# A change to a kernel

A Trainium2 kernel in raw Bass. Each change is traced through the code before it is run; then its result is given, and at the end why.

## The inputs

From the reference program:

~~~python
D_MODEL = 1024
BATCH = 1
SEQ = 512
DEPTH = 1
DEC_BATCH = 8
DEC_SEQ = 1
PAST_LEN = 2048
PAGE_SIZE = 128
HEAD_DIM = 64
N_HEADS = D_MODEL // HEAD_DIM
N_KV = 4
HPG = N_HEADS // N_KV
CMP_STRIDE = 16
CMP_BLOCK = 2 * CMP_STRIDE
CMP_HIDDEN = HEAD_DIM
SEL_BLOCK = 64
N_SELECT = 16
WINDOW = 512
Q_BLOCK = 128
S5_WIDTH = D_MODEL // 2
S5_CH = 16
S5_GROUPS = S5_WIDTH // S5_CH
S5_STATE = 64
D_FF = 4 * D_MODEL
D_Q = N_HEADS * HEAD_DIM
D_KV = N_KV * HEAD_DIM
D_IN = D_Q + 6 * D_KV + 3 * N_HEADS + S5_WIDTH + 2 * D_MODEL
SPLITS = [D_Q, D_Q + 6 * D_KV, D_Q + 6 * D_KV + 3 * N_HEADS, D_Q + 6 * D_KV + 3 * N_HEADS + S5_WIDTH]
EPS = 1e-6
NEG = -1e30
FORCE = 1e4
WIN_CACHE = min(WINDOW, PAST_LEN)
N_PAGES = PAST_LEN // PAGE_SIZE
N_PHYS = DEC_BATCH * N_PAGES + max(1, (DEC_BATCH * N_PAGES) // 4)
kernel_name = 'nsa_s5_gated_hybrid_step'
~~~

The reference program's inputs, by name, type and shape:

~~~text
x_prompt: float32 [1, 512, 1024]
x_sample: float32 [8, 1, 1024]
cache_kv_cmp: float32 [160, 128, 2, 4, 64]
cache_kv_slc: float32 [160, 128, 2, 4, 64]
state_kv_win: float32 [8, 512, 2, 4, 64]
state_s5: float32 [8, 32, 64, 2]
page_table: int32 [8, 16]
norm_mix_pre: float32 [1024]
norm_mix_post: float32 [1024]
norm_mlp_pre: float32 [1024]
norm_mlp_post: float32 [1024]
w_in: float32 [1024, 5168]
cmp_pe_k: float32 [32, 64]
cmp_w1_k: float32 [32, 64, 64]
cmp_w2_k: float32 [64, 64]
cmp_pe_v: float32 [32, 64]
cmp_w1_v: float32 [32, 64, 64]
cmp_w2_v: float32 [64, 64]
s5_a_re: float32 [32, 64]
s5_a_im: float32 [32, 64]
s5_log_dt: float32 [32]
s5_b_re: float32 [32, 64, 16]
s5_b_im: float32 [32, 64, 16]
s5_c_re: float32 [32, 16, 64]
s5_c_im: float32 [32, 16, 64]
s5_d: float32 [512]
s5_w_glu: float32 [512, 512]
s5_b_glu: float32 [512]
w_branch_nsa: float32 [1024, 1024]
w_branch_s5: float32 [512, 1024]
w_out: float32 [1024, 1024]
w_mlp_up: float32 [1024, 4096]
w_mlp_down: float32 [4096, 1024]
~~~

## The kernel

This version passes the check below. Parts that the changes do not touch are left out, as marked.

~~~python
from contextlib import ExitStack
import numpy as np
import concourse.bass as bass
from concourse import mybir
ALU = mybir.AluOpType
ACT = mybir.ActivationFunctionType
AX = mybir.AxisListType.X
F32 = mybir.dt.float32
BF16 = mybir.dt.bfloat16
I32 = mybir.dt.int32
P = 128
D = 1024
KD = D // P
T = 512
TT = T // P
NB = 8
NT = T + NB
HALF = NT // 2
PAGE = 128
N_PAGES = 16
N_PHYS = 160
NG, HPG, DH = 4, 4, 64
NH = NG * HPG
KVW = 2 * NG * DH
STRIDE = 16
NCH = N_PAGES * PAGE // STRIDE
NC = NCH - 1
NCP = T // STRIDE - 1
SELB = 64
NSEL = 33
TOPK = 16
WIN = 512
G5, N5, C5 = 32, 64, 16
NST = G5 // 2
FF = 4096
KF = FF // P
EPS = 1e-6
NEG = -1e30
FORCE = 1e4
C_KV = 1024
C_GN = C_KV + 3 * KVW
C_U = C_GN + 3 * NH
C_GM = C_U + 512
TWO_PI = 2.0 * np.pi
RND = 12582912.0
SLOT = 4096
NS = 3
CO_ID = 0
CO_MASK = CO_ID + P
CO_CMASK = CO_MASK + P
CO_ROWV = CO_CMASK + TT * NCP
CO_HSUM = CO_ROWV + TT
CO_HSUMT = CO_HSUM + 32
CO_BM = CO_HSUMT + P
CO_BMT = CO_BM + NB
CO_HM = CO_BMT + P
CO_ROW = CO_HM + NH
CO_GM16 = CO_ROW + 2
CO_PG = CO_GM16 + 4 * NB
CO_N = CO_PG + 4
# ... lines 61 to 81 left out
MLP_SEQ = [("up", 0), ("up", 1), ("down", 0), ("up", 2), ("down", 1), ("up", 3), ("down", 2), ("down", 3)]
SU = [(kind, 0, x) for x in range(4) for kind in ("ga", "gb", "na", "s5")] + [("out", 0, x) for x in range(4)]
W_OUT, W_UP = 16, 20
SU += [(kind, c, x) for kind, c in MLP_SEQ for x in range(4)]
W_END = len(SU) - 4
# ... lines 87 to 105 left out
PLAN = stream_plan()
SLAB = {(k, a): n for n, (k, a, _, _) in enumerate(PLAN)}
def landed_counts(who):
    counts, total = [], [0] * NS
    for n, entry in enumerate(PLAN):
        total[n % NS] += 16 * entry[2 + who]
        counts.append(total[n % NS])
    return counts
LANDED = [landed_counts(0), landed_counts(1)]
# ... lines 115 to 133 left out
HEAD_UNITS, REST_UNITS = projection_units()
UNITS = HEAD_UNITS + REST_UNITS
N_UNITS_A = len(UNITS)
SLOT_AFTER = (4, 10, 13, 17, 19, 24, 27, 29, 32, 36, 39, 40, 41, 42, 44)
def output_order():
    at = {}
    for q in range(4):
        i = 4 * q
        at[i + 3] = [(i, 0), (i, 1), (i + 1, 0)]
        at[i + 4] = [(i + 1, 1), (i + 2, 0)]
        at[i + 5] = [(i + 2, 1), (i + 3, 0)]
        at[i + 6] = [(i + 3, 1)]
    return at
Y_AT = output_order()
N_SLOTS = NST + 3
KV_TILES = [(c, m) for c in range(3) for m in range(4)]
def build(nc, a):
    with ExitStack() as ctx:
        def sb(name, shape, dt=F32):
            return ctx.enter_context(nc.sbuf_tensor(name, shape, dt))
        def sem(name):
            return ctx.enter_context(nc.semaphore(name))
# ... lines 156 to 159 left out
        hT = sb("hT", [P, KD, NT])
        QO = sb("QO", [P, 2 * KD * NT])
        KVU = sb("KVU", [P, 12 * NT])
        kvs = sb("kvs", [NB, 3 * KVW])
        R = sb("R", [P, 17920])
# ... lines 165 to 173 left out
        def tiny(n):
            used[0] += n
            assert used[0] <= 1696
            return small[:, used[0] - n:used[0]]
        gT = tiny(2 * KD).rearrange("p (w k) -> p w k", w=2)
# ... lines 179 to 185 left out
        epsb = tiny(1)
# ... lines 187 to 199 left out
        pmx = tiny(4)
        PS = ctx.enter_context(nc.psum_tensor("PS", [P, 8, 512], F32))
# ... lines 202 to 223 left out
        yg_ready = sem("yg_ready")
        ssq_ready = sem("ssq_ready")
        root_ready = sem("root_ready")
        xn_ready = sem("xn_ready")
        xnt_full = sem("xnt_full")
        xnt_free = sem("xnt_free")
        pair_full = sem("pair_full")
        pair_free = sem("pair_free")
        ldt_ready = sem("ldt_ready")
        ang_ready = sem("ang_ready")
        trig_ready = sem("trig_ready")
        unit_ready = sem("unit_ready")
        bb_ready = sem("bb_ready")
# ... lines 237 to 299 left out
        x1_ready = sem("x1_ready")
# ... lines 301 to 309 left out
        yt_full = sem("yt_full")
# ... lines 311 to 324 left out
        BBT = R[:, 0:4096].rearrange("p (r i c) -> p r i c", r=2, i=NST)
        CCT = R[:, 4096:8192].rearrange("p (r i c) -> p r i c", r=2, i=NST)
        BBP = R[:, 8192:12288].rearrange("p (r i c) -> p r i c", r=2, i=NST)
        CCP = R[:, 12288:16384].rearrange("p (r i c) -> p r i c", r=2, i=NST)
        TAB = R[:, 8192:16384].rearrange("p (s r i t) -> p s r i t", s=2, r=2, i=4)
        WK = R[:, 16384:16896]
        STS = QO[:, KD * NT:KD * NT + 256].rearrange("p (c r) -> p c r", r=2)
        STP = QO[0:NST, KD * NT + 256:KD * NT + 512].rearrange("p (c r) -> p c r", r=2)
# ... lines 333 to 340 left out
        UPB = [(WK[:, 160 + 32 * k:176 + 32 * k], WK[:, 176 + 32 * k:192 + 32 * k]) for k in range(5)]
        EXT = (PS[:, 6, :], QO[:, 1040:1552])
        BAS = KVU[:, 4 * NT:4 * NT + 2048].rearrange("p (r i t) -> p r i t", r=2, i=NST)
        BAK = R[:, 16896:17920].rearrange("p (r i t) -> p r i t", r=2, i=NST // 2)
# ... lines 345 to 347 left out
        BU_BANK = (4, 5, 7)
# ... lines 349 to 351 left out
        XT = QO[:, KD * NT:KD * NT + 4096].rearrange("p (s c) -> p s c", s=8)
        w1c = R[:, 0:4096].rearrange("p (k c) -> p k c", k=2)[:, :, 0:1024].rearrange("p k (s h) -> p k s h", s=8)
        w2 = R[:, 1024:1152]
        SH = R[:, 3680:4192]
        PRE = R[:, 4192:4704]
        GEL = R[:, 4704:5216]
# ... lines 358 to 360 left out
        ROWST = R[:, 9824:9824 + 6144].rearrange("p (w c) -> p w c", w=3)
        QP = R[:, 9824:10336].rearrange("p (q b c) -> p q b c", q=2, b=NB)
        SA = R[:, 11872:13921]
        SW = R[:, 13921:14434]
        SC = R[:, 14434:14563]
        IMP = R[0:32, 14564:14697]
        SSEL = R[0:32, 14700:14733]
        SELX = R[:, 14740:14773]
        GH = R[:, 14780:14828]
        CMPA = R[0:32, 14828:15917].rearrange("p (j i) -> p j i", j=NSEL)
        CMPB = R[0:32, 1536:2625].rearrange("p (j i) -> p j i", j=NSEL)
        TIE = R[0:32, 2625:3714].rearrange("p (j i) -> p j i", j=NSEL)
        PTA = R[:, 1536:4096].rearrange("p (g c) -> p g c", c=P)
        PTN = R[0:NB, 4096:4352].rearrange("p (r c) -> p r c", r=2)
        PTC = R[:, 4352:4480]
        PNB = R[:, 4480:4496].rearrange("p (r b) -> p r b", r=2)
        OD = R[:, 4496:5008].rearrange("p (x d) -> p x d", d=DH)
        OS = R[:, 5008:5136].rearrange("p (b d) -> p b d", d=DH)
        KCZ = R[:, 16672:16796].rearrange("p (q j n) -> p q j n", q=2, j=2)
        PP = R[:, 9824:11872].rearrange("p (s r c) -> p s r c", s=2, r=2)
        PTP = R[:, 11872:13920].rearrange("p (s k c) -> p s k c", s=2, k=2)
        VZ = R[:, 0:1024].rearrange("p (g h d) -> p g h d", g=NG, h=HPG)
        PTPC = [R[:, c:c + 512].rearrange("p (g c) -> p g c", g=NG) for c in (14784, 15296, 15808, 1024)]
        PCF = R[:, 5216:5216 + TT * NH * 32].rearrange("p (t h n) -> p t h n", t=TT, h=NH)
        PCP = PCF[:, :, :, 0:NCP]
        sgl = R[:, 0:4 * NT].rearrange("p (k t) -> p k t", t=NT)
        RES = [KVU[:, 2 * NT * j:2 * NT * j + 2 * NT].rearrange("p (s t) -> p s t", s=2) for j in range(4)]
        mT = R[:, 14 * NT:22 * NT].rearrange("p (k t) -> p k t", t=NT)
        zo = R[:, 0:8 * NT].rearrange("p (k t) -> p k t", t=NT)
        TO = R[:, 4160:7280].rearrange("p (i k t) -> p i k t", i=3, k=4)
        TU = R[:, 2080:3640].rearrange("p (i k t) -> p i k t", i=3, k=2)
        ytm = KVU[:, 0:5 * D].rearrange("p (t d) -> p t d", d=D)
        x1 = QO[:, 0:5 * D].rearrange("p (t d) -> p t d", d=D)
# ... lines 394 to 396 left out
        F = R[:, 0:2 * KD * NT].rearrange("p (s k t) -> p s k t", s=2, k=KD)
        TF = R[:, 8320:11440].rearrange("p (i k t) -> p i k t", i=3, k=4)
        TH = R[:, 11440:14560].rearrange("p (i k t) -> p i k t", i=3, k=4)
        WSB = [R[:, 14560:16608], QO[:, 0:2048], QO[:, 5 * D:7 * D]]
        CXB = [[R[:, c:c + HALF] for c in (16608, 16868, 17128, 17388)],
# ... lines 402 to 404 left out
        def weight_sums(w):
            ws = WSB[0 if w % 2 == 0 else 1 if w < W_OUT else 2].rearrange("p (i k c) -> p i k c", i=4, k=4)
            return [ws[:, j, 0:2] if SU[w][0] == "s5" else ws[:, j] for j in range(4)]
        def unit_work(w):
            return CXB[0 if w % 2 == 0 else 1 if w < W_OUT else 2 if w < W_UP else 3]
# ... lines 410 to 412 left out
        def unit_blocks(w):
            kind, c, x = SU[w]
            lo, hi = slice(0, HALF), slice(HALF, NT)
            if w < W_OUT:
                dst = RES[("ga", "gb", "na", "s5").index(kind)]
                return dst[:, 0, lo], dst[:, 0, hi], dst[:, 1, lo], dst[:, 1, hi]
            dst = zo if kind == "out" else F[:, c % 2] if kind == "up" else yacc
            return dst[:, 2 * x, lo], dst[:, 2 * x, hi], dst[:, 2 * x + 1, lo], dst[:, 2 * x + 1, hi]
        YT_AFTER = {W_OUT + 1: (0, (0, 1)), W_OUT + 2: (0, (2, 3)), W_OUT + 3: (0, (6, 7)),
                    W_END + 1: (1, (0, 1)), W_END + 2: (1, (2, 3)), W_END + 3: (1, (6, 7))}
        YT_INSIDE = {W_OUT + 3: (0, (4, 5)), W_END + 3: (1, (4, 5))}
        NONE = (0, ())
        YT_BASE = (W_OUT, W_END)
        def yt_tiles(table, w):
            g, tiles = table.get(w, NONE)
            return [(g, m) for m in tiles]
        BANK_USES = []
# ... lines 430 to 434 left out
        BANK_AT = {use: i for i, use in enumerate(BANK_USES)}
        def bank_of(*use):
            return PS[:, BANK_AT[use] % 8, :]
        def product_of(w, i):
            return bank_of("p", w, i)[:, 0:HALF]
        def unit_weights(w):
            kind, c, x = SU[w]
            if w < W_OUT:
                n = SLAB[("gate" if kind in ("ga", "gb") else "branch", (x,))]
                at, nk = {"ga": (0, 8), "gb": (2048, 8), "na": (0, 8), "s5": (2048, 4)}[kind]
                S, c0 = slab(n)[:, at:at + 256 * nk].rearrange("p (k c) -> p k c", k=nk), 0
            else:
                n, nk = SLAB[(kind, (x // 2,) if kind == "out" else (c, x // 2))], KD
                S, c0 = slab(n).rearrange("p (k c) -> p k c", k=KD), 2 * P * (x % 2)
            lo, hi = slice(0, nk // 2), slice(nk // 2, nk)
            return (n, S[:, lo, c0:c0 + P], S[:, hi, c0:c0 + P], S[:, lo, c0 + P:c0 + 2 * P],
                    S[:, hi, c0 + P:c0 + 2 * P])
        def adds_up(w):
            return SU[w][0] == "down" and SU[w][1] > 0
        def slab(n):
            return stream[:, n % NS, :]
        def slab_page(arg, x, keys):
            b = 2 * (x // 4) + arg[1] if keys else 4 * arg[1] + x // 4
            return b * N_PAGES + 4 * arg[0] + x % 4
        def wait_slab(eng, n):
            if PLAN[n][2]:
                eng.wait_ge(slab_in[n % NS], LANDED[0][n])
            if PLAN[n][3]:
                eng.wait_ge(rows_in[n % NS], LANDED[1][n])
        def pair(u):
            return PS[:, 2 * (u % 2):2 * (u % 2) + 2, :]
        def halves(ap):
            return ap.rearrange("p (h t) -> p h t", h=2)
        UA = N_UNITS_A
        U_GLU = UA
        CB = [NB] + list(range(NB))
        CW = [(0, NB, 0, kind) for kind in range(2)]
        CW += [(1 + b, b, half, kind) for b in range(NB) for half in range(2) for kind in range(2)]
        KR = [(q, 2 * jj + bh, p) for q in range(5) for bh in range(2) for p in range(2) for jj in range(4)]
        TASKS = [(t, p, h, r, 2 if t < 2 else 1) for t in range(TT) for p in range(2)
                 for h in range(0, HPG, 2 if t < 2 else 1) for r in range(2)]
        NTK = len(TASKS)
        R_SE, R_IMP, R_SEL, R_SA = 9, 14, 30, 73
        R_CS = [34 + 10 * t for t in range(TT)]
        R_CE = [r + 5 for r in R_CS]
        PT_BANK = (5, 6, 7, 5, 6, 7, 5, 6, 7, 5)
        V_STEPS = [(kind, bh, q) for bh in range(2) for kind, q in
                   [("own", 0), ("win", 0)] + [("page", q) for q in range(4)]]
        V_AT = {1 + 4 * i: step for i, step in enumerate(V_STEPS)}
        def softmaxes(n):
            nx = TASKS[n][4]
            return [(nx * j + x, x, j, 256 * x) for x in range(nx) for j in range(2)]
        def score_block(n, j, c0):
            t = TASKS[n][0]
            return PS[:, 2 * (n % 2) + j, c0:c0 + P * (t + 1)]
        def scale_probs(eng, n, i, x, j, c0):
            t, p, h, r, nx = TASKS[n]
            col = 3 * ((2 * p + j) * HPG + h + x) + 1 + r
            k = 4 * (n % 2) + i
            S = PP[:, n % 2, j, c0:c0 + P * (t + 1)]
            return eng.tensor_scalar(S, S, ainv[:, k:k + 1], gtm[:, t, col:col + 1], ALU.mult, ALU.mult)
        def blocks(n, ap, w):
            if TASKS[n][4] == 1:
                return ap[:, 0:w].unsqueeze(1)
            return ap.rearrange("p (x c) -> p x c", x=2)[:, :, 0:w]
        def out_block(n):
            t, p, h, r, nx = TASKS[n]
            return oT[:, 4 * p + h:4 * p + h + nx, P * t:P * t + P]
        block = ctx.enter_context(nc.Block())
        @block.sync
        def _(sp):
# ... lines 506 to 513 left out
            def small_loads():
                for dst, name in ((s5d, "s5_d"), (bglu, "s5_b_glu")):
                    sp.dma_start(dst[:, :], a[name].rearrange("(k p) -> p k", p=P),
                                 allow_slow_non_contiguous=True).then_inc(vec_in, 16)
                sp.dma_start(pages[:, :], a["page_table"].rearrange("b (o n) -> o (b n)", o=1).to_broadcast(
                    [P, NB * N_PAGES])).then_inc(pages_in, 16)
            def state_load():
                sp.wait_ge(xn_ready, TT + 1)
                sp.dma_start(st0, a["state_s5"].rearrange("b (i g) n r -> (b i) (g n r)", g=2)).then_inc(h0_in, 16)
            wq = a["w_in"].rearrange("(k p) c -> p k c", p=P)
            slc = a["cache_kv_slc"].rearrange("n t k g d -> n t (k g d)")
            def compression_weights():
                sp.wait_ge(bu_full, 10)
                for k, kv in enumerate("kv"):
                    w1 = a[f"cmp_w1_{kv}"].rearrange("(f q s) (e i) h -> f q i (s e) h", f=2, q=4, e=2)
                    pe_ = a[f"cmp_pe_{kv}"].rearrange("(f q s) (e i) -> q i f (s e)", f=2, q=4, e=2)
                    for q in range(4):
                        for f in range(2):
                            col = 64 * (f ^ k)
                            sp.dma_start(w1c[32 * q:32 * q + 32, k, :, col:col + 64], w1[f, q]).then_inc(w1_in, 16)
                            sp.dma_start(peT[32 * q:32 * q + 32, k, f], pe_[q, :, f],
                                         allow_slow_non_contiguous=True).then_inc(w1_in, 16)
                    for half in range(2):
                        sp.dma_start(w2[64 * k:64 * k + 64, 64 * half:64 * half + 64],
                                     a[f"cmp_w2_{kv}"]).then_inc(w1_in, 16)
            for n, (kind, arg, count, _) in enumerate(PLAN):
# ... lines 540 to 545 left out
                S = slab(n)
                done = slab_in[n % NS]
                if kind == "win":
                    c0, w = arg
                    sp.dma_start(S[:, 0:KD * w].rearrange("p (k c) -> p k c", c=w),
                                 wq[:, :, c0:c0 + w]).then_inc(done, 16)
                    if n == 1:
                        small_loads()
                    if n == 2:
                        state_load()
                elif kind == "q":
                    dst = S.rearrange("p (k h j d) -> p k h j d", k=KD, h=HPG, j=2)
                    for j in range(2):
                        for h in range(HPG):
                            c0 = ((2 * arg[0] + j) * HPG + h) * DH
                            sp.dma_start(dst[:, :, h, j, :], wq[:, :, c0:c0 + DH]).then_inc(done, 16)
                elif kind == "cmp":
                    for s_ in kv_store:
                        sp.wait_ge(s_, 16)
                    for q in range(4):
                        sp.dma_start(S[32 * q:32 * q + 32, 0:2048], a["kv_cmp_prompt"].rearrange(
                            "o (n q s) k g d -> q (o n) (s k g d)", q=4, s=4)[q]).then_inc(done, 16)
                elif kind == "winrows":
                    kv, bh = arg
                    dst = S.rearrange("p (b g c) -> p b g c", b=4, g=4)
                    for b4 in range(4):
                        src = a["state_kv_win"][4 * bh + b4 if kv else 2 * b4 + bh].rearrange("(g t) k x d -> t k g (x d)", t=P)[:, kv]
                        sp.dma_start(dst[:, b4], src).then_inc(done, 16)
                elif kind in ("kpage", "vpage"):
                    sp.wait_ge(pages_in, 16)
                    kv = int(kind == "vpage")
                    dst = S.rearrange("p (x c) -> p x c", x=16)
                    for x in range(0, 16, 1 + (kind == "kpage")):
                        at = slab_page(arg, x, kind == "kpage")
                        v = sp.value_load(pages[0:1, at:at + 1], min_val=0, max_val=N_PHYS - 1)
                        sp.dma_start(dst[:, x, :], slc[bass.DynSlice(v, 1)].rearrange("o t c -> (o t) c")
                                     [:, 256 * kv:256 * kv + 256]).then_inc(done, 16)
                elif kind == "glu":
                    sp.dma_start(S[:, 0:2048].rearrange("p (k c) -> p k c", k=4),
                                 a["s5_w_glu"].rearrange("(k p) c -> p k c", p=P)).then_inc(done, 16)
                elif kind == "gate":
                    dst = S.rearrange("p (w k c) -> p w k c", w=2, c=2 * P)
                    for w in range(2):
                        c0 = C_GM + w * D + 2 * P * arg[0]
                        sp.dma_start(dst[:, w], wq[:, :, c0:c0 + 2 * P]).then_inc(done, 16)
                elif kind == "branch":
                    c0 = 2 * P * arg[0]
                    dst = S[:, 0:2048].rearrange("p (k c) -> p k c", c=2 * P)
                    wn = a["w_branch_nsa"].rearrange("(q j h d) c -> q j d h c", q=2, j=2, h=HPG)
                    for q in range(2):
                        for j in range(2):
                            sp.dma_start(dst[64 * j:64 * j + 64, 4 * q:4 * q + 4, :],
                                         wn[q, j][:, :, c0:c0 + 2 * P]).then_inc(done, 16)
                    sp.dma_start(S[:, 2048:3072].rearrange("p (k c) -> p k c", c=2 * P),
                                 a["w_branch_s5"].rearrange("(k p) c -> p k c", p=P)[:, :, c0:c0 + 2 * P]
                                 ).then_inc(done, 16)
                elif kind == "out":
                    sp.dma_start(S.rearrange("p (k c) -> p k c", c=512),
                                 a["w_out"].rearrange("(k p) c -> p k c", p=P)[:, :, 512 * arg[0]:512 * arg[0] + 512]
                                 ).then_inc(done, 16)
                elif kind == "up":
                    sp.dma_start(S.rearrange("p (k c) -> p k c", c=512),
                                 a["w_mlp_up"].rearrange("(k p) c -> p k c", p=P)
                                 [:, :, D * arg[0] + 512 * arg[1]:D * arg[0] + 512 * arg[1] + 512]).then_inc(done, 16)
                elif kind == "down":
                    sp.dma_start(S.rearrange("p (k c) -> p k c", c=512),
                                 a["w_mlp_down"].rearrange("(k p) c -> p k c", p=P)
                                 [:, KD * arg[0]:KD * arg[0] + KD, 512 * arg[1]:512 * arg[1] + 512]).then_inc(done, 16)
        ROWS = [P] * TT + [NB]
        N_PAR = 3
        NORM_UNITS = [(t, half) for t in range(5) for half in range(2)]
        @block.gpsimd
        def _(pool):
            n_ch = [0]
            def link(ins):
                n_ch[0] += 1
                ins.then_inc(pool_ch, 1)
                pool.wait_ge(pool_ch, n_ch[0])
            nc.gpsimd.memset(R[:, 8192:12288], 0.0).then_inc(zero_ready, 1)
            nc.gpsimd.memset(R[:, 12288:16384], 0.0).then_inc(zero_ready, 1)
            for r, name in enumerate(("s5_b_re", "s5_b_im")):
                for g in range(2):
                    pool.dma_start(bld[64 * g:64 * g + 64, r, :, :], a[name].rearrange("(i g) n c -> g n i c", g=2)[g],
                                   allow_slow_non_contiguous=True).then_inc(bld_in, 16)
            pool.wait_ge(unit_ready, 1)
            def extend(out_r, out_i, in_r, in_i, u_r, u_i, wk):
                nc.gpsimd.tensor_tensor(out_r, in_r, u_r, ALU.mult)
                link(nc.gpsimd.tensor_tensor(wk, in_i, u_i, ALU.mult))
                link(nc.gpsimd.tensor_tensor(out_r, out_r, wk, ALU.subtract))
                nc.gpsimd.tensor_tensor(out_i, in_r, u_i, ALU.mult)
                link(nc.gpsimd.tensor_tensor(wk, in_i, u_r, ALU.mult))
                link(nc.gpsimd.tensor_tensor(out_i, out_i, wk, ALU.add))
            def square(to, of):
                (vr, vi), (xr, xi) = to, of
                nc.gpsimd.tensor_tensor(tp0, xi, xi, ALU.mult)
                link(nc.gpsimd.tensor_tensor(tp1, xr, xi, ALU.mult))
                link(nc.gpsimd.tensor_tensor(vr, xr, xr, ALU.mult))
                nc.gpsimd.tensor_tensor(vr, vr, tp0, ALU.subtract)
                link(nc.gpsimd.tensor_tensor(vi, tp1, tp1, ALU.add))
# ... lines 645 to 676 left out
            for n, (kind, arg, _, count) in enumerate(PLAN):
# ... lines 678 to 680 left out
                if kind == "cmp":
                    b, half = arg
                    for c in range(2):
                        pool.indirect_dma_start(
                            slab(n)[:, 2048 * c:2048 * c + 2048], None, cmp_rows, bass.IndirectOffsetOnAxis(
                                ap=row_cmp[:, 4 * b + 2 * half + c:4 * b + 2 * half + c + 1], axis=0)).then_inc(rows_in[n % NS], 16)
                    continue
                dst = slab(n).rearrange("p (x c) -> p x c", x=16)
# ... lines 689 to 707 left out
            G = nc.gpsimd.tensor_tensor
# ... lines 709 to 729 left out
        def _(act):
            n_ch = [0]
            def link(ins):
                n_ch[0] += 1
                ins.then_inc(act_ch, 1)
                act.wait_ge(act_ch, n_ch[0])
            def root(c0, c1, rows):
                return nc.scalar.activation(ssq[0:rows, c0:c1], ssq[0:rows, c0:c1], ACT.Sqrt, scale=1.0 / D,
                                            bias=epsb[0:rows, :])
            def rms(src, junk_, ready):
                for t, r in enumerate(ROWS):
                    ready(t)
                    link(nc.scalar.activation(junk_[0:r, :], src[0:r, t, :], ACT.Square,
                                              accum_out=ssq[0:r, t:t + 1]))
                    root(t, t + 1, r).then_inc(root_ready, 1)
            for k, name in enumerate(("s5_a_re", "s5_a_im")):
                act.dma_start(nat[:, k, :], a[name].rearrange("(i g) n -> i (g n)", g=2)).then_inc(par_in, 16)
            act.dma_start(ldt2, a["s5_log_dt"].rearrange("(i g) -> i g", g=2)).then_inc(par_in, 16)
            act.wait_ge(par_ready, 1)
            nc.scalar.activation(dt, ldt, ACT.Exp).then_inc(ldt_ready, 1)
            act.wait_ge(eps_ready, 1)
            rms(xtm, junk, lambda t: act.wait_ge(x_in[t], 16))
            act.wait_ge(ang_ready, 1)
            nc.scalar.activation(mag, mag, ACT.Exp)
            nc.scalar.activation(sn, ang2, ACT.Sin)
            nc.scalar.activation(sh, ang2, ACT.Sin, scale=0.5).then_inc(trig_ready, 1)
            act.wait_ge(zero_ready, 2)
            for r, name in enumerate(("s5_c_re", "s5_c_im")):
# ... lines 758 to 764 left out
            for u, unit in enumerate(UNITS):
# ... lines 766 to 790 left out
                elif kind == "tr":
# ... lines 792 to 801 left out
                    nc.scalar.activation(dst, pr[:, 0, :].rearrange("p (t c) -> p t c", t=TT),
                                         ACT.Copy).then_inc(pair_free, 1)
                    act.wait_ge(pair_free, u + 1)
                    name = ("kv_cmp_prompt", "kv_slc_prompt", "kv_win_prompt")[c]
# ... lines 806 to 847 left out
            def xt_evac(r, w):
                act.wait_ge(xt_full, r + 1)
                if r >= 8:
                    act.wait_ge(xt_used, r - 7)
                bank = 6 + r % 2
                nc.scalar.activation(XT[:, r % 8, 0:w], PS[:, bank, 0:w], ACT.Copy).then_inc(xt_ready, 1)
            def gelu(k, b):
                w = 4 * (NC if b < NB else NCP)
                act.wait_ge(pre_ready, k + 1)
                if k:
                    act.wait_ge(l2_full, k)
                nc.scalar.activation(GEL[:, 0:w], PRE[:, 0:w], ACT.Gelu_apprx_tanh).then_inc(gelu_ready, 1)
# ... lines 860 to 898 left out
            for n in range(NTK + 3):
# ... lines 900 to 909 left out
                if 2 <= n <= NTK + 1:
# ... lines 911 to 915 left out
                    nc.scalar.activation(blocks(m, PTP[:, m % 2, 0, :], P * (t + 1)),
                                         blocks(m, PS[:, 5, :], P * (t + 1)), ACT.Copy).then_inc(at_a, 1)
                if n >= 3 and TASKS[n - 3][3] == 1:
                    act.wait_ge(ao_full, n - 2)
                    nx = TASKS[n - 3][4]
                    nc.scalar.activation(out_block(n - 3), PS[:, 7, 0:P * nx].rearrange("p (x c) -> p x c", x=nx),
                                         ACT.Copy).then_inc(ao_free, 1)
            act.wait_ge(ao_free, NTK // 2)
            for m in range(4):
# ... lines 925 to 928 left out
            def gates(w):
                if 0 <= w < W_OUT and SU[w][0] in ("ga", "gb"):
                    act.wait_ge(pr_added, 5 * w + 5)
                    act.wait_ge(sum_ready, w + 1)
                    g = RES[("ga", "gb").index(SU[w][0])]
                    nc.scalar.activation(g, g, ACT.Sigmoid).then_inc(sig_ready, 1)
            def row_squares(tiles):
                for g, m in tiles:
                    done = KD * g + m
                    act.wait_ge(yg_ready, done + 1)
                    if done:
                        act.wait_ge(yt_sq, done)
                    for t in range(TT):
                        nc.scalar.activation(sqj[:, t, :], bank_of("t", g, m)[:, P * t:P * t + P], ACT.Square,
                                             accum_out=sqm[:, t, m:m + 1])
                    nc.scalar.activation(sqj[0:NB, TT, :], bank_of("s", g, m)[0:NB, 0:P], ACT.Square,
                                         accum_out=sqm[0:NB, TT, m:m + 1]).then_inc(yt_sq, 1)
            for w in range(len(SU)):
# ... lines 947 to 950 left out
                for i, to in ((1, q1), (2, p5)):
                    act.wait_ge(pr_full, 7 * w + i)
                    nc.scalar.activation(to, product_of(w, i), ACT.Copy).then_inc(pr_copied, 1)
                gates(w - 1)
                if w == W_OUT:
                    act.wait_ge(pr_added, 5 * W_OUT)
                    act.wait_ge(sum_ready, W_OUT)
                    act.dma_start(x1[:, 0:TT, :], a["x_prompt"].rearrange("o (t p) d -> p (o t) d", p=P)
                                  ).then_inc(x2_in, 16)
                    act.dma_start(x1[0:NB, TT, :], a["x_sample"].rearrange("b o d -> (b o) d")).then_inc(x2_in, 16)
                    act.dma_start(gain, a["norm_mix_post"].rearrange("(o d) -> o d", o=1).to_broadcast([P, D])
                                  ).then_inc(gain_in, 16)
                row_squares(yt_tiles(YT_INSIDE, w) + yt_tiles(YT_AFTER, w))
                if w == W_UP - 1:
                    act.wait_ge(ssq_ready, 1)
                    root(0, TT, P)
                    root(TT, TT + 1, NB).then_inc(root_ready, 1)
                    rms(x1, R[:, 0:D], lambda t: act.wait_ge(x1_ready, t + 1))
                    act.dma_start(gain, a["norm_mlp_post"].rearrange("(o d) -> o d", o=1).to_broadcast([P, D])
                                  ).then_inc(gain_in, 16)
            act.wait_ge(ssq_ready, 2)
            root(0, TT, P)
            root(TT, TT + 1, NB).then_inc(root_ready, 1)
            for t in range(5):
                act.wait_ge(x1_ready, 6 + t)
                if t < TT:
                    act.dma_start(a["y_prompt"][0, P * t:P * t + P, :], x1[:, t, :]).then_inc(stores, 16)
                else:
                    act.dma_start(a["y_sample"].rearrange("b o d -> (b o) d"), x1[0:NB, TT, :]).then_inc(stores, 16)
            act.wait_ge(stores, 16 * 8)
        @block.vector
        def _(dve):
            n_ch = [0]
            def link(ins):
                n_ch[0] += 1
                ins.then_inc(dve_ch, 1)
                dve.wait_ge(dve_ch, n_ch[0])
            V = nc.vector
            V.memset(epsb, EPS).then_inc(eps_ready, 1)
            def pre_norm(first, src, dst, gains, roots, make=None):
                def evac(t):
                    for half in range(2):
                        v = first + 2 * t + half
                        w = ROWS[t]
                        dve.wait_ge(xnt_full, v + 1)
                        V.tensor_tensor(hT[:, 4 * half:4 * half + 4, P * t:P * t + w],
                                        PS[:, 4 + v % 4, 0:4 * w].rearrange("p (k c) -> p k c", k=4),
                                        gains[:, 4 * half:4 * half + 4].unsqueeze(2).to_broadcast([P, 4, w]),
                                        ALU.mult).then_inc(xnt_free, 1)
                if make:
                    make(0)
                for t, r in enumerate(ROWS):
                    if make and t + 1 < len(ROWS):
                        make(t + 1)
                    dve.wait_ge(root_ready, roots + t + 1)
                    link(V.reciprocal(rstd[0:r, t:t + 1], ssq[0:r, t:t + 1]))
                    if t >= 2:
                        dve.wait_ge(xnt_full, first + 2 * (t - 1))
                    V.tensor_scalar(dst[0:r, t % 2, :], src[0:r, t, :], rstd[0:r, t:t + 1], None,
                                    ALU.mult).then_inc(xn_ready, 1)
                    if t:
                        evac(t - 1)
                evac(4)
# ... lines 1014 to 1047 left out
            CR, CI = (x.unsqueeze(2).to_broadcast([P, NST, C5]) for x in (cor, coi))
# ... lines 1049 to 1061 left out
            def extend(out_r, out_i, in_r, in_i, u_r, u_i, shape):
                w0, w1 = (e[:, 0:shape[0] * shape[1]].rearrange("p (i t) -> p i t", i=shape[0]) for e in EXT)
                V.tensor_tensor(w0, in_i, u_i, ALU.mult)
                V.tensor_tensor(w1, in_i, u_r, ALU.mult)
                V.tensor_tensor(out_r, in_r, u_r, ALU.mult)
                link(V.tensor_tensor(out_i, in_r, u_i, ALU.mult))
                V.tensor_tensor(out_r, out_r, w0, ALU.subtract)
                link(V.tensor_tensor(out_i, out_i, w1, ALU.add))
# ... lines 1070 to 1090 left out
            def y_evac(q):
                dve.wait_ge(h_used, 4 * q + 4)
                V.scalar_tensor_tensor(uT[:, q, 0:T], uT[:, q, 0:T], s5d[:, q:q + 1], PS[:, 6, 0:T],
                                       ALU.mult, ALU.add).then_inc(y_free, 1)
            def sample_states():
                dve.wait_ge(pair_free, UNITS.index(("bus",)) + 1)
                w4 = [w[:, 0:P].rearrange("p (b i) -> p b i", b=NB) for w in W5[0:4]]
                AR, AI, NI = (x.unsqueeze(1).to_broadcast([P, NB, NST]) for x in (abr, abi, nabi))
# ... lines 1099 to 1240 left out
            def selected(q):
                dve.wait_ge(s_full, q + 1)
                link(V.tensor_tensor(SA[:, 512 * q:512 * q + 512].rearrange("p (j t) -> p j t", t=SELB),
                                     PS[:, q, :].rearrange("p (j t) -> p j t", t=SELB),
                                     SELX[:, 8 * q:8 * q + 8].unsqueeze(2).to_broadcast([P, 8, SELB]), ALU.add))
                link(V.reduce_max(pmx[:, q:q + 1], SA[:, 512 * q:512 * q + 512 + (q == 3)], AX))
# ... lines 1247 to 1282 left out
            selected(3)
            V.reduce_max(dmx[:, 1:2], pmx, AX, negate=True).then_inc(samax, 1)
            compressed(3)
            dve.wait_ge(saexp, 1)
# ... lines 1287 to 1294 left out
            link(V.tensor_copy(SW[:, 0:512], PS[:, 4, :]))
            V.reduce_max(dmx[:, 2:3], SW[:, 1:513], AX, negate=True).then_inc(smax, 1)
            dve.wait_ge(sexp, 1)
            link(V.reciprocal(dinv[:, 2:3], dsm[:, 2:3]))
# ... lines 1299 to 1305 left out
            for n in range(NTK + 2):
                if n < NTK:
# ... lines 1308 to 1310 left out
                    S = PS[:, bank:bank + 2, :]
                    if nx == 2:
                        S = S.rearrange("p j (x c) -> p (j x) c", x=2)
                    D_ = S[:, :, P * t:P * t + P]
                    V.tensor_tensor(D_, D_, causal.to_broadcast([P, 2 * nx, P]), ALU.add).then_inc(as_mask, 1)
                    dve.wait_ge(as_mask, n + 1)
                    V.reduce_max(amx[:, k:k + 2 * nx], S[:, :, 0:P * (t + 1)], AX, negate=True).then_inc(as_max, 1)
                if 1 <= n <= NTK:
                    m = n - 1
# ... lines 1320 to 1357 left out
            def token_sums(B, to, kh=4):
                B11, B12, B21, B22 = (B[:, k, t] for k in (slice(0, kh), slice(kh, 2 * kh))
                                      for t in (slice(0, HALF), slice(HALF, NT)))
                link(V.tensor_tensor(to[:, 0], B12, B11, ALU.subtract))
                link(V.tensor_tensor(to[:, 1], B22, to[:, 0], ALU.subtract))
                V.tensor_tensor(B12, B22, B12, ALU.subtract)
                return V.tensor_tensor(to[:, 2], B21, to[:, 1], ALU.subtract)
            def row_scales(which):
                dve.wait_ge(yt_sq, KD * which + KD)
                V.tensor_reduce(ssq[:, 0:TT], sqm[:, 0:TT, :], AX, ALU.add)
                V.tensor_reduce(ssq[0:NB, TT:5], sqm[0:NB, TT:5, :], AX, ALU.add).then_inc(ssq_ready, 1)
                dve.wait_ge(root_ready, 6 + 6 * which)
                V.reciprocal(rstd[:, 0:TT], ssq[:, 0:TT])
                link(V.reciprocal(rstd[0:NB, TT:5], ssq[0:NB, TT:5]))
            def add(t):
                r = ROWS[t]
                V.scalar_tensor_tensor(x1[0:r, t, :], ytm[0:r, t, :], rstd[0:r, t:t + 1], x1[0:r, t, :],
                                       ALU.mult, ALU.add).then_inc(x1_ready, 1)
            dve.wait_ge(ao_free, NTK // 2)
            token_sums(hT, TH).then_inc(th_ready, 1)
            for i in range(4):
                weight_sum(0, i)
# ... lines 1380 to 1394 left out
            def yt_gain(g, m):
                dve.wait_ge(yt_full, KD * g + m + 1)
                c = slice(P * m, P * m + P)
                sample = yts[:, c] if g else ytm[0:NB, TT, c]
                prompt = ytp[:, :, c] if g else ytm[:, 0:TT, c]
                V.tensor_tensor(sample, bank_of("s", g, m)[0:NB, 0:P], gain[0:NB, c], ALU.mult)
                V.tensor_tensor(prompt, bank_of("t", g, m).rearrange("p (t c) -> p t c", t=TT),
                                gain[:, c].unsqueeze(1).to_broadcast([P, TT, P]), ALU.mult).then_inc(yg_ready, 1)
            def merge(kind, x):
                if kind == "na":
                    dve.wait_ge(sig_ready, 2 * x + 1)
                    link(V.tensor_tensor(RES[0], RES[0], RES[2], ALU.mult))
                if kind == "s5":
                    dve.wait_ge(sig_ready, 2 * x + 2)
                    link(V.tensor_tensor(RES[1], RES[1], RES[3], ALU.mult))
                    V.tensor_tensor(mT[:, 2 * x:2 * x + 2], RES[0], RES[1], ALU.add).then_inc(mix_ready, 1)
                    dve.wait_ge(mix_ready, x + 1)
            for w, (kind, c, x) in enumerate(SU):
# ... lines 1413 to 1415 left out
                def add_product(i, to, other):
                    dve.wait_ge(pr_full, 7 * w + i)
                    V.tensor_tensor(to, product_of(w, i), other, ALU.add).then_inc(pr_added, 1)
# ... lines 1419 to 1466 left out
                for g, m in yt_tiles(YT_AFTER, w):
                    yt_gain(g, m)
                if w == W_UP - 1:
                    row_scales(0)
                    dve.wait_ge(x2_in, 32)
                    pre_norm(10, x1, xn2, gT[:, 1, :], 6, add)
                    dve.wait_ge(xnt_free, 20)
                    token_sums(hT, TH).then_inc(th_ready, 1)
            row_scales(1)
            for t, r in enumerate(ROWS):
                y = ytp[:, t, :] if t < TT else yts
                V.scalar_tensor_tensor(x1[0:r, t, :], y, rstd[0:r, t:t + 1], x1[0:r, t, :],
                                       ALU.mult, ALU.add).then_inc(x1_ready, 1)
        @block.tensor
        def _(pe):
            M = nc.tensor.matmul
            def tp(out, in_, rows=P):
                return nc.tensor.transpose(out, in_, ident[0:rows, 0:rows])
            def norm_transposes(first, src):
                for v0, (t, half) in enumerate(NORM_UNITS):
                    v = first + v0
                    r = ROWS[t]
                    pe.wait_ge(xn_ready, first // 2 + t + 1)
                    if v >= 4:
                        pe.wait_ge(xnt_free, v - 3)
                    for k in range(4):
                        ins = tp(PS[:, 4 + v % 4, r * k:r * k + r],
                                 src[0:r, t % 2, P * (4 * half + k):P * (4 * half + k) + P], r)
                    ins.then_inc(xnt_full, 1)
            def open_pair(u):
                if u >= 2:
                    pe.wait_ge(pair_free, u - 1)
            def gemm(u, lhs, rhs, w=P):
                n = len(lhs)
                for hf in range(2):
                    for k in range(n):
                        ins = M(pair(u)[0:w, hf, 0:HALF], lhs[k], rhs[k][:, HALF * hf:HALF * hf + HALF],
                                start=(k == 0), stop=(k == n - 1))
                return ins
            def back(u, src, w=P):
                for t in range(TT):
                    tp(pair(u)[:, 0, w * t:w * t + w], src[0:w, P * t:P * t + P], w)
                return tp(pair(u)[0:NB, 1, 0:w], src[0:w, T:NT], w)
# ... lines 1510 to 1515 left out
            norm_transposes(0, xn)
            pe.wait_ge(xnt_free, 10)
            last_of = {}
            for u, unit in enumerate(UNITS):
                if unit[0] == "gemm":
                    last_of[SLAB[unit[1]]] = u
            def projection(u, unit):
# ... lines 1523 to 1527 left out
                if kind == "gemm":
# ... lines 1529 to 1532 left out
                    S = slab(n)[:, 0:KD * width].rearrange("p (k c) -> p k c", c=width)
# ... lines 1534 to 1586 left out
                def bu(i, r):
                    rows = slice(32 * (i % 4), 32 * (i % 4) + 32)
                    return M(PS[:, BU_BANK[(2 * i + r) % 3], :], BBT[rows, r, i, :], uT[rows, i // 4, 0:T],
                             start=True, stop=True)
# ... lines 1591 to 1650 left out
            def layer2(k):
                n = NC if CB[k] < NB else NCP
                pe.wait_ge(gelu_ready, k + 1)
                M(PS[:, 2 * (k % 2), 0:4 * n], w2[0:64, :], GEL[0:64, 0:4 * n], start=True, stop=True)
                for g in range(4):
                    ins = M(PS[0:n, 2 * (k % 2) + 1, 64 * g:64 * g + 64], GEL[64:128, n * g:n * g + n], w2[64:128, 0:64],
                            start=True, stop=True)
                ins.then_inc(l2_full, 1)
# ... lines 1659 to 1671 left out
            M(PS[:, 4, 0:3 * NH], consts[0:NB, CO_BMT:CO_BMT + P], gs8[0:NB, :], start=True,
              stop=True).then_inc(sc_full, 1)
            def key_t(r):
                q, b, p = KR[r]
# ... lines 1676 to 1679 left out
                S = slab(n).rearrange("p (b g c) -> p b g c", b=4, g=4)
# ... lines 1681 to 1688 left out
            def key_s(r0):
                pe.wait_ge(xt_ready, r0 + 4)
                if r0 == 64:
                    pe.wait_ge(sc_max, 1)
                for r in range(r0, r0 + 4):
                    q, b, p = KR[r]
                    jj, bh = b // 2, b % 2
                    M(PS[32 * jj:32 * jj + 32, q, :], QP[:, p, b, :], XT[:, r % 8, :],
                      start=(bh == 0 and p == 0), stop=(bh == 1 and p == 1)).then_inc(xt_used, 1)
                if r0 % 16 == 12:
                    pe.wait_ge(xt_used, r0 + 4)
                    pe.sem_inc(s_full, 1)
            for r in range(len(KR) + 1):
# ... lines 1702 to 1705 left out
                if r == R_IMP:
                    pe.wait_ge(pc_ready, 1)
                    M(PS[0:32, 5, 0:NC], consts[:, CO_HSUM:CO_HSUM + 32], SC[:, 0:NC], start=True,
                      stop=True).then_inc(imp_full, 1)
                if r in R_CS:
                    t = R_CS.index(r)
# ... lines 1712 to 1721 left out
                if r == R_SEL:
                    pe.wait_ge(sel_ready, 1)
                    M(PS[:, 5, 0:NSEL], consts[0:32, CO_HSUMT:CO_HSUMT + P], SSEL, start=True,
                      stop=True).then_inc(selx_full, 1)
            def scores(n):
                t, p, h, r, nx = TASKS[n]
                if n >= 2:
                    pe.wait_ge(as_exp, n - 1)
                for i, x, j, c0 in softmaxes(n):
                    ins = M(score_block(n, j, c0), qT[64 * j:64 * j + 64, 4 * p + h + x, P * t:P * t + P],
                            kT[64 * j:64 * j + 64, 2 * r + p, 0:P * (t + 1)], start=True, stop=True)
                ins.then_inc(as_full, 1)
# ... lines 1734 to 1785 left out
            def rows_of(b):
                return PS[32 * (b % 4):32 * (b % 4) + NH, 4, 256 * (b // 4):256 * (b // 4) + 256]
            def decode_values(kind, bh, q):
# ... lines 1789 to 1800 left out
                S = slab(n).rearrange("p (b g c) -> p b g c", b=4, g=4)
# ... lines 1802 to 1833 left out
            S = slab(n)[:, 0:2048].rearrange("p (k c) -> p k c", k=4)
# ... lines 1835 to 1846 left out
            def wait_bank(*use):
                at = BANK_AT[use] - 8
                if at < 0:
                    return
                what, w, i = BANK_USES[at]
                if what == "p" and i <= 2:
                    pe.wait_ge(pr_copied, 2 * w + i)
                elif what == "p":
                    pe.wait_ge(pr_added, 5 * w + i - 2)
                else:
                    pe.wait_ge(yt_sq, KD * w + i + 1)
                    pe.wait_ge(yg_ready, KD * w + i + 1)
            def product(w, i, lhs, rhs):
                wait_bank("p", w, i)
                nk = 2 if SU[w][0] == "s5" else 4
                for k in range(nk):
                    ins = M(product_of(w, i), lhs[:, k, :], rhs[:, k, :], start=(k == 0), stop=(k == nk - 1))
                ins.then_inc(pr_full, 1)
            def yt_backs(tiles):
                for g, m in tiles:
                    src = yacc if g else zo
                    if m % 2 == 0:
                        pe.wait_ge(pr_added, 5 * (YT_BASE[g] + m // 2) + 5)
                        pe.wait_ge(sum_ready, YT_BASE[g] + m // 2 + 1)
                    wait_bank("t", g, m)
                    wait_bank("s", g, m)
                    for t in range(TT):
                        tp(bank_of("t", g, m)[:, P * t:P * t + P], src[:, m, P * t:P * t + P])
                    tp(bank_of("s", g, m)[0:NB, 0:P], src[:, m, T:NT]).then_inc(yt_full, 1)
            for w, (kind, c, x) in enumerate(SU):
                if w == W_UP:
                    norm_transposes(10, xn2)
                    pe.wait_ge(xnt_free, 20)
                n, A11, A12, A21, A22 = unit_weights(w)
                S1, S2, S3, S4 = weight_sums(w)
                if kind in ("ga", "gb", "up"):
                    B, TB = hT, TH
                elif kind == "na":
                    B, TB = oT, TO
                    pe.wait_ge(to_ready, 1)
                elif kind == "s5":
                    B, TB = uT, TU
                    pe.wait_ge(tu_ready, 1)
                elif kind == "out":
                    B, TB = mT, TH
                    pe.wait_ge(mix_ready, 2)
                else:
                    B, TB = F[:, c % 2], TH if c == 3 else TF
# ... lines 1895 to 1927 left out
INPUTS = ["x_prompt", "x_sample", "cache_kv_cmp", "cache_kv_slc", "state_kv_win", "state_s5", "page_table",
# ... lines 1929 to 1932 left out
KVS = (2, NG, DH)
OUTPUTS = [("y_prompt", (1, T, D)), ("y_sample", (NB, 1, D)),
# ... lines 1935 to 1938 left out
def kernel(**inputs):
# ... lines 1940 to 1946 left out
    for name, v in given.items():
        arrays[f"in_{name}"] = v
        aps[name] = nc.dram_tensor(f"in_{name}", v.shape, mybir.dt.from_np(v.dtype), kind="ExternalInput").ap()
    for name, shape in OUTPUTS:
        aps[name] = nc.dram_tensor(f"out_{name}", shape, F32, kind="ExternalOutput").ap()
# ... lines 1952 to 1955 left out
~~~

## The check

Each version is built for the chip and then run in the instruction-level simulator with its race detector on. The run must end, and the outputs must be finite and agree with the reference within bounds. A version can fail by a data race, a semaphore race, a deadlock, NaN or inf, wrong values, a read of memory that it has not written, or a refusal by the build. The simulator fills memory that was never written with NaN and refuses most reads of bytes that still belong to an earlier tile.

## Change 1, to the kernel above

~~~diff
--- before.py
+++ after.py
@@ -227,6 +227,7 @@
         xn_ready = sem("xn_ready")
         xnt_full = sem("xnt_full")
         xnt_free = sem("xnt_free")
+        xnt_free_a = sem("xnt_free_a")
         pair_full = sem("pair_full")
         pair_free = sem("pair_free")
         ldt_ready = sem("ldt_ready")
@@ -736,12 +737,24 @@
             def root(c0, c1, rows):
                 return nc.scalar.activation(ssq[0:rows, c0:c1], ssq[0:rows, c0:c1], ACT.Sqrt, scale=1.0 / D,
                                             bias=epsb[0:rows, :])
-            def rms(src, junk_, ready):
+            def norm_halves(t):
+                w = ROWS[t]
+                v = 10 + 2 * t + 1
+                act.wait_ge(xnt_full, v + 1)
+                for k in range(4):
+                    ins = nc.scalar.activation(hT[:, 4 + k, P * t:P * t + w], PS[:, 4 + v % 4, w * k:w * k + w],
+                                               ACT.Copy, scale=gT[:, 1, 4 + k:5 + k])
+                ins.then_inc(xnt_free_a, 1)
+            def rms(src, junk_, ready, halves_too=False):
                 for t, r in enumerate(ROWS):
                     ready(t)
                     link(nc.scalar.activation(junk_[0:r, :], src[0:r, t, :], ACT.Square,
                                               accum_out=ssq[0:r, t:t + 1]))
                     root(t, t + 1, r).then_inc(root_ready, 1)
+                    if halves_too and t:
+                        norm_halves(t - 1)
+                if halves_too:
+                    norm_halves(TT)
             for k, name in enumerate(("s5_a_re", "s5_a_im")):
                 act.dma_start(nat[:, k, :], a[name].rearrange("(i g) n -> i (g n)", g=2)).then_inc(par_in, 16)
             act.dma_start(ldt2, a["s5_log_dt"].rearrange("(i g) -> i g", g=2)).then_inc(par_in, 16)
@@ -935,7 +948,7 @@
             def row_squares(tiles):
                 for g, m in tiles:
                     done = KD * g + m
-                    act.wait_ge(yg_ready, done + 1)
+                    act.wait_ge(yt_full, done + 1)
                     if done:
                         act.wait_ge(yt_sq, done)
                     for t in range(TT):
@@ -962,10 +975,11 @@
                                   ).then_inc(gain_in, 16)
                 row_squares(yt_tiles(YT_INSIDE, w) + yt_tiles(YT_AFTER, w))
                 if w == W_UP - 1:
+                    nc.scalar.activation(pmx[:, 0:1], epsb, ACT.Sqrt)
                     act.wait_ge(ssq_ready, 1)
                     root(0, TT, P)
                     root(TT, TT + 1, NB).then_inc(root_ready, 1)
-                    rms(x1, R[:, 0:D], lambda t: act.wait_ge(x1_ready, t + 1))
+                    rms(x1, R[:, 0:D], lambda t: act.wait_ge(x1_ready, t + 1), True)
                     act.dma_start(gain, a["norm_mlp_post"].rearrange("(o d) -> o d", o=1).to_broadcast([P, D])
                                   ).then_inc(gain_in, 16)
             act.wait_ge(ssq_ready, 2)
@@ -989,7 +1003,7 @@
             V.memset(epsb, EPS).then_inc(eps_ready, 1)
             def pre_norm(first, src, dst, gains, roots, make=None):
                 def evac(t):
-                    for half in range(2):
+                    for half in range(1 if make else 2):
                         v = first + 2 * t + half
                         w = ROWS[t]
                         dve.wait_ge(xnt_full, v + 1)
@@ -1470,7 +1484,8 @@
                     row_scales(0)
                     dve.wait_ge(x2_in, 32)
                     pre_norm(10, x1, xn2, gT[:, 1, :], 6, add)
-                    dve.wait_ge(xnt_free, 20)
+                    dve.wait_ge(xnt_free, 15)
+                    dve.wait_ge(xnt_free_a, 5)
                     token_sums(hT, TH).then_inc(th_ready, 1)
             row_scales(1)
             for t, r in enumerate(ROWS):
@@ -1487,7 +1502,11 @@
                     v = first + v0
                     r = ROWS[t]
                     pe.wait_ge(xn_ready, first // 2 + t + 1)
-                    if v >= 4:
+                    if first and half and v0 >= 4:
+                        pe.wait_ge(xnt_free_a, t - 1)
+                    elif first and v0 >= 4:
+                        pe.wait_ge(xnt_free, first + t - 1)
+                    elif v >= 4 and not first:
                         pe.wait_ge(xnt_free, v - 3)
                     for k in range(4):
                         ins = tp(PS[:, 4 + v % 4, r * k:r * k + r],
@@ -1876,7 +1895,8 @@
             for w, (kind, c, x) in enumerate(SU):
                 if w == W_UP:
                     norm_transposes(10, xn2)
-                    pe.wait_ge(xnt_free, 20)
+                    pe.wait_ge(xnt_free, 15)
+                    pe.wait_ge(xnt_free_a, 5)
                 n, A11, A12, A21, A22 = unit_weights(w)
                 S1, S2, S3, S4 = weight_sums(w)
                 if kind in ("ga", "gb", "up"):
~~~

### Trace

1. The hunks, in order.
 - Semaphores: `xnt_free_a` is new.
 - ACT helper: `norm_halves(t)` reads PS bank `4 + v % 4` with v = 11 + 2t, writes `hT[:, 4:8]`, takes `gT[:, 1, ...]` as scale and increments `xnt_free_a`. `rms` gains `halves_too`.
 - `row_squares`: the wait on `yg_ready, done + 1` becomes `yt_full, done + 1`.
 - ACT at w == W_UP - 1: a one-column Sqrt from `epsb` into `pmx[:, 0:1]`, and `rms(..., True)`.
 - DVE `evac`: only half 0 when `make` is given.
 - DVE after the second pre_norm: `xnt_free` 15 and `xnt_free_a` 5.
 - PE `norm_transposes`: new waits for `first` = 10.
 - PE at W_UP: `xnt_free` 15 and `xnt_free_a` 5.

2. Counts of the split evacuation. The first norm still gives `xnt_free` 10 increments, because `make` is None there and both halves run. The second gives one increment per tile, so evac(0..4) takes it to 11..15. `norm_halves` gives `xnt_free_a` 1..5. Both final waits (15 and 5) match these totals.

3. Bank reuse in the second norm. v0 = 4 is t = 2, half 0, v = 14, bank 6. The earlier user is v = 10, freed by evac(0) at 11, and the wait is `first + t - 1` = 11. v0 = 5 is v = 15, bank 7. Its earlier user is v = 11, freed by `norm_halves(0)` at 1, and the wait is t - 1 = 1. The last pair is v = 18, bank 6 (after v = 14, evac(2) = 13, wait 13) and v = 19, bank 7 (after v = 15, t = 2, third increment, wait 3). All of them name the right reader.

4. The first four transposes now have no free-wait. The old waits were for 7..10, already reached after the first norm, so they held nothing. What protects banks 4..7 is `xn_ready` 6, which DVE raises only after `row_scales(0)`, and that waits `yt_sq` 8. All squares are then finished, and DVE's own gain reads come earlier on its FIFO queue. This closes.

5. Is there a cycle between ACT and DVE? ACT at t = 1 waits `x1_ready` 2 (DVE `make(1)` in trip 0), does root 1, then waits `xnt_full` 12 in `norm_halves(0)`. That needs PE v = 10, 11, hence `xn_ready` 6, hence DVE trip 0, hence root_ready 7, which ACT raised at t = 0. At t = 3 ACT waits `x1_ready` 4, made in DVE trip 2, which needs root_ready 9 from ACT at t = 2 and `xnt_full` 12. At t = 4 ACT does its root before `norm_halves(3)`, and DVE trip 3 needs only root 10. DVE trip 4 waits `xnt_full` 16, that is v = 15, which needs `xnt_free_a` 1, already given. After the loop `norm_halves(4)` needs v = 19, which needs `xnt_free_a` 3, from `norm_halves(2)` at t = 3. There is no cycle.

6. Operands of `norm_halves`. Input is fp32 PSUM [128, w], output SBUF [128, w], scale a [128, 1] column. The Trainium skill's page on ScalarE activation LUTs allows scale as a per-partition pointer. For t = 4, w = 8 and the transposes fill `8k:8k+8` on all 128 partitions, so every byte read was written. `hT[:, 4:8]` is disjoint from the DVE half `hT[:, 0:4]`. Earlier PE reads of `hT` precede the PE transposes whose `xnt_full` ACT waits on. Only the fourth activation increments; ScalarE's queue is strict FIFO, and this is an engine-attached update on the last one.

7. `pmx[:, 0:1]` by ACT. Its printed users are `selected(q)` and the `dmx` reduce, both on DVE in the decode part, long before `ao_free`, `pr_added` and the rest of the unit waits. `epsb` was written before `eps_ready`. No one reads `pmx` afterwards in printed lines. Harmless.

8. The changed wait in `row_squares`. Writers: PE transposes into `bank_of("t", g, m)` and `bank_of("s", g, m)`, and the last raises `yt_full`. Readers: DVE `yt_gain` waits `dve.wait_ge(yt_full, KD * g + m + 1)` and reads `bank_of("s", g, m)[0:NB, 0:P]`, then the whole 512 columns of `bank_of("t", g, m)`. ACT now waits the same `yt_full` value and reads four 128-column pieces of the same "t" bank, then the "s" bank.

9. Is anything left between the two readers? For g = 0, m = 0, done = 0: ACT waits `yt_full` 1 and nothing else; DVE waits `yt_full` 1 and nothing else. For m = 3, ACT also waits `yt_sq` 3, its own earlier increments. For m = 7 it waits `yt_sq` 7, again its own. `yt_gain` has no wait on `yt_sq`. The former `act.wait_ge(yg_ready, done + 1)` was the only edge from DVE's read to ACT's read of that bank. PE's `wait_bank` checks both `yt_sq` and `yg_ready`, but it guards only the next write.

10. Does an unordered pair of reads matter? Data is not altered, so a purely byte-based view sees no hazard. But both touch one bank on all four quadrants. The Trainium skill's page on PSUM says any two different engines on one bank × quadrant at once raise `PSUM_COLLISION`, ScalarE-read with VectorE-read included, with wrong data returned to the readers. The overlap is easy to reach: both engines are released by the same increment. ACT's four pieces and DVE's 512-column read each last several hundred ns.

11. Other consequences of the lost edge. The `gain` reload by ACT in W_UP - 1 follows `ssq_ready` 1, raised by DVE after all its gains of g = 0, so that is ordered. Bank reuse by PE still waits on both readers. These close; the bank overlap does not.

12. Weighing. The riskiest new data access, ACT writing half of `hT`, is closed by `xnt_full` v + 1 on one side and `xnt_free_a` 5 on the other. The counts and the progress order hold. The remaining fault is step 9: ACT and DVE read the same "t" and "s" banks with no order. The one doubt is whether the checker treats read against read in a bank as a conflict. The forecast is a PSUM bank conflict at the first transposed-back tiles of the out projection, before the changed norm is reached.

Verdict before the run: it fails with a data race (chance of passing: 34 in 100).

### Result

The version failed with a data race.

~~~text
PsumBankConflict: PSUM bank conflict (core 0): Activation READ(PS) and the earlier DVE READ(PS) both use PSUM bank 6, partitions 0-31, and nothing orders them: the earlier instruction is DVE instruction #1063 and engine Activation is only synchronized with DVE instructions through #1052.
Prior Instruction I-7799 : DVE TensorTensor out=[dt.float32@KVU_set:[[6240, 128], [1024, 4], [1, 128]]] in=[dt.float32@PS_set+3072:[[4096, 128], [1, 512]], dt.float32@QO_set+7168:[[8320, 128], [0, 4], [1, 128]]] op=AluOpType.mult  update:S[yg_ready]++1
Current Instruction I-5297 : ACT Activation wait:S[yt_full]>=1 out=[dt.float32@KVU_set+5120:[[6240, 128], [1, 128]], dt.float32@small_set+443:[[1696, 128], [1, 1]]] in=[dt.float32@PS_set+3072:[[4096, 128], [1, 128]], 0, 1, 0] func=ActivationFunctionType.Square 
~~~

## Trying a fix

Step 9 found this fault. DVE #1063 is the `yt_gain` multiply reading PSUM bank 6 and raising `yg_ready`; the Activation Square waits only `yt_full` >= 1. Restoring the `yg_ready` wait in `row_squares` supplies the missing edge for the "t" and "s" banks and both values of g.

~~~diff
--- before.py
+++ after.py
@@ -949,5 +949,5 @@
                 for g, m in tiles:
                     done = KD * g + m
-                    act.wait_ge(yt_full, done + 1)
+                    act.wait_ge(yg_ready, done + 1)
                     if done:
                         act.wait_ge(yt_sq, done)
~~~

`yg_ready` is raised by the later of DVE's two gain reads, after its own `yt_full` wait, so ACT follows both the PE writes and the DVE reads. No count or tile changes, and DVE does not wait on `yt_sq` before these gains, so no cycle appears. The split second norm now runs for the first time; its banks alternate between DVE and ACT and its counts close. The main doubt is an order that rests on left-out lines. Chance of passing: 90 in 100.

The patched version passed the check.

The run confirms that, with the `yg_ready` wait back, the simulator passes the rest of the change; the patched version was not run on a chip. The patch cures the fault and gives up releasing `row_squares` by `yt_full`. A `yt_sq` wait in `yt_gain` is the other, untested place. The forecast's "DVE does not wait on `yt_sq` before these gains" is false for g = 1: `row_scales(0)` waited `yt_sq` 8.

## Why change 1 failed

The rule, from the message and from the Trainium skill's page on PSUM, is that two engines on one bank and quadrant need an order even when both read. In the passing kernel the wait of `row_squares` on `yg_ready` was that order.

A chip could be harmed too, where the two reads overlap in time: the page reports `PSUM_COLLISION` with status 1004 and mostly wrong data for a ScalarE read beside a VectorE read. Not run on a chip here.

The trace in hindsight. Step 9 decided it, and step 10 brought the PSUM rule. Step 5 is false in a detail: DVE trip 3 needs more than root 10, since it also waits `xnt_full` 14 before its `tensor_scalar` and 15 in `evac(2)`. In trip 2, `make(3)` comes before the waits for root 9 and `xnt_full` 12, so it does not need them. Its conclusion stands: 14 covers only transposes without a free-wait, and v = 14 needs `xn_ready` 8 from trip 2 and `xnt_free` 11 from `evac(0)`, both already given. The counts of steps 2 and 3 hold. The result settles the doubt of step 12, whether read against read counts as a conflict: it does. The patched version passed with the split evacuation still in, which agrees with steps 2 to 7 in the simulator. Step 7 rested partly on left-out lines, as it said with "in printed lines".

To carry over. When a change moves a PSUM reader's wait from another reader's completion semaphore to the producer's, check whether the two engines now read one bank and quadrant at once; two reads still collide there.
